# A change to a kernel

A Trainium2 kernel in raw Bass. Each change is traced through the code before it is run; then its result is given, and at the end why.

## The inputs

From the reference program:

~~~python
D_MODEL = 1024
BATCH = 1
SEQ = 256
DEPTH = 1
CTX_LEN = 256
GRID_W = 64
POOL_WINDOWS = (2, 4, 8, 16)
POOL_GROUPS = len(POOL_WINDOWS)
POOL_GROUP_DIM = 128
POOL_WIDTH = POOL_GROUPS * POOL_GROUP_DIM
GLA_HEADS = 4
GLA_DK = D_MODEL // 2
GLA_DV = D_MODEL
GLA_HK = GLA_DK // GLA_HEADS
GLA_HV = GLA_DV // GLA_HEADS
GLA_GATE_RANK = 16
GLA_GATE_NORMALIZER = 16.0
GLA_CHUNK = 64
N_BRANCHES = 2
IN_WIDTHS = (POOL_WIDTH, GLA_DK, GLA_DK, GLA_DV, GLA_DV, N_BRANCHES * D_MODEL, 2 * GLA_GATE_RANK)
IN_SPLITS = tuple(int(s) for s in np.cumsum(IN_WIDTHS)[:-1])
D_IN = int(sum(IN_WIDTHS))
N_GROUPS = 4
EXPERTS_PER_GROUP = 8
N_EXPERTS = N_GROUPS * EXPERTS_PER_GROUP
TOP_K_IN_GROUP = 2
D_EXPERT = D_MODEL // 2
MOD_CHUNKS = 6
EPS = 1e-6
DEPTH_2 = 2
CHUNK = 64
RMS_EPS = 1e-6
DN_WIDTH = D_MODEL // 2
DN_DHEAD = 128
DN_HEADS = DN_WIDTH // DN_DHEAD
DN_CONV = 4
SA_WIDTH = D_MODEL // 4
SA_DHEAD = 64
SA_HEADS = SA_WIDTH // SA_DHEAD
SA_DKV = SA_DHEAD
IDX_HEADS = 4
def setup_inputs(seed=0):
    out = dict(first_inputs(seed))
    for name, value in second_inputs(seed + 1).items():
        if name != "x":
            out[name + "_2"] = value
    return out
def setup_inputs(seed=0):
    import zlib
    import numpy as np
    out = dict(_drawn_inputs(seed))
    spreads = {}
    factors = {'router_grp_b': 8.0,
     'router_exp_b': 4.342,
     'hg_lb_2': 8.0,
     'hg_norm_2': 10.397,
     'gla_onorm_g': 2.914,
     'dn_norm_2': 5.892,
     'g_ffn_post_2': 3.044}
    for name, (base, spread) in spreads.items():
        noise = np.random.default_rng([zlib.crc32(name.encode()), seed]).standard_normal(out[name].shape)
        drawn = base * np.exp(spread * noise) if base else spread * noise
        out[name] = jnp.asarray(drawn.astype(out[name].dtype))
    for name, factor in factors.items():
        out[name] = (out[name] * factor).astype(out[name].dtype)
    return out
~~~

## The kernel

This version passes the check below. Parts that the changes do not touch are left out, as marked.

~~~python
from contextlib import ExitStack
import numpy as np
import concourse.bass as bass
from concourse import mybir
ALU = mybir.AluOpType
ACT = mybir.ActivationFunctionType
F32 = mybir.dt.float32
I32 = mybir.dt.int32
AX = mybir.AxisListType
P = 128
D = 1024
T = 256
KT = D // P
TT = T // P
# ... lines 15 to 31 left out
SLOTS = 64
FEW = 32
FIXED, LARGE = 8, 8
VISITS, GATHERS = 16, 12
PAIRS = N_EXP // 2
# ... lines 37 to 107 left out
    offs, arrs, at = {}, [], 0
# ... lines 109 to 126 left out
    at = 0
# ... lines 128 to 132 left out
def build(nc, W, out):
    offs, _ = constants()
    ctx = ExitStack()
    with ctx:
# ... lines 137 to 157 left out
        xT = sb("xT", [P, KT, T])
# ... lines 159 to 172 left out
        PS = ctx.enter_context(nc.psum_tensor("PS", [P, 8, 512], F32))
# ... lines 174 to 184 left out
        ml = [sem(f"expert_in{i}") for i in range(6)]
        w1_read, w3_read, y_full = sem("w1_read"), sem("w3_read"), sem("y_full")
# ... lines 187 to 192 left out
        def S(name):
            return sem(name)
# ... lines 195 to 197 left out
            def bank(self, pe, key):
                b = self.banks[len(self.at) % len(self.banks)]
                if bank_uses[b]:
                    pe.wait_ge(psum_free[b], bank_uses[b])
                bank_uses[b] += 1
                units_done[0] += 1
                self.at[(self.layer, key)] = (units_done[0], b, bank_uses[b])
                return b
# ... lines 206 to 221 left out
        ph1, ph2, ph3 = Phase(range(1, 8)), Phase(range(4, 8)), Phase([4, 5, 6, 7, 0, 1, 2, 3])
        def th(t):
            return slice(t * P, (t + 1) * P)
# ... lines 225 to 362 left out
        ytok = A2.take(D)
        PT = A2.take(T)
        hid_few = hid.rearrange("p f s -> p (f s)")[:, 0:4 * SLOTS].rearrange("p (f s) -> p f s", f=4)
# ... lines 366 to 404 left out
        sc3 = A3.take(KT, T)
# ... lines 406 to 506 left out
        g2b = A3.view[:, 15360:15360 + KT * P].rearrange("p (k c) -> p k c", k=KT)
# ... lines 508 to 518 left out
        at = 0
# ... lines 520 to 559 left out
        MOD_SLABS = ((0, 1), (2, 3), (4, 5), (6, 7))
        for n, after in enumerate((("u", 0), ("gate", 0), ("gate", 1), ("gate", 3))):
            ks = MOD_SLABS[n]
# ... lines 563 to 591 left out
        LATE_BASE = loaded1[1] + 32 * (T // FEW)
# ... lines 593 to 621 left out
        def _(pe):
# ... lines 623 to 651 left out
            def modulation(h, ns):
                for n in ns:
                    src, arrived, count = first_place(h, n)
                    pe.wait_ge(arrived, count)
                    for k in range(2):
                        for j in range(4):
                            last = mm(PS[32 * j:32 * (j + 1), 0, T * h:T * (h + 1)], csil[:, 2 * n + k, :],
                                      src[:, k, j // 2, (j % 2) * T:(j % 2 + 1) * T],
                                      start=(n == 0 and k == 0), stop=(n == FIRST_PIECES - 1 and k == 1),
                                      skip_group_check=True)
# ... lines 662 to 859 left out
            for h in range(GH):
                for n, group in enumerate(KV_UNITS):
# ... lines 862 to 876 left out
                for t in range(TT):
                    place = slice(t * 256, (t + 1) * 256)
                    mm(PS[:, b, place], scT[:, h, t, :], vtok[:, 2 + t, h * 256:(h + 1) * 256], start=(t == 0),
                       stop=False, skip_group_check=True)
                    for d in range(2):
                        for c in (2 * t, 2 * t + 1):
# ... lines 883 to 885 left out
                            last = mm(PS[r, b, place], qd[:, d, h, c * CH:(c + 1) * CH], st, start=False,
                                      stop=(c == NCH - 1 and d == 1), skip_group_check=True)
# ... lines 888 to 914 left out
            def out_steps(step):
                for j in range(2):
# ... lines 917 to 921 left out
                    elif step == "two":
# ... lines 923 to 944 left out
                    for i in range(2):
                        for k in range(4):
                            last = mm(PS[:, ph1.place((bank, "wo", j)), th(i)], w4[:, k, th(i)], b4[:, k, :],
                                      start=(step in ("one", "two", "five") and i == 0 and k == 0),
                                      stop=(step in ("two", "four", "three") and i == 1 and k == 3), skip_group_check=True)
# ... lines 950 to 984 left out
            def clear(banks):
                for z in banks:
                    mm(PS[:, z, :], ytok[:, 0:P], ytok[:, 0:512], start=True, stop=True)
# ... lines 988 to 992 left out
            mm(PS[:, b, 0:32], C("before"), m32[0][:, 0], start=True, stop=False, skip_group_check=True)
            for o in (32, 64):
                mm(PS[:, b, o:o + 32], C("ones"), m32[0][:, 0], start=False, stop=False, skip_group_check=True)
            clear(range(2, 3))
            pe.wait_ge(S("routing"), 2)
            mm(PS[:, b, 64:96], C("ones"), m32[0][:, 1], start=False, stop=False, skip_group_check=True)
            mm(PS[:, b, 32:64], C("before"), m32[0][:, 1], start=False, stop=True, skip_group_check=True).then_inc(psum_full, 1)
            clear(range(3, 4))
            rounds = pe.alloc_register("rounds")
# ... lines 1002 to 1009 left out
            def scatter(f):
                return mm(PS[:, f // 2, (f % 2) * T:(f % 2 + 1) * T], ytok[:, f * P:(f + 1) * P], PT,
                          start=False, stop=False, skip_group_check=True)
            def expert_slab(s, k):
                return ring[:, s, :].rearrange("p (k n) -> p k n", k=k)
            def weight_rows(e, j, k, spare):
# ... lines 1016 to 1019 left out
                return expert_slab(2 * j + e, KT)[:, k, :]
# ... lines 1021 to 1026 left out
            def visit(i, m, spare, first=False):
# ... lines 1028 to 1030 left out
                for j in range(2):
                    for e in range(2):
                        if j and e and spare:
                            pe.wait_ge(lent_in, i * 8 * len(fourth_parts) + LENT_BASE)
                        elif j and e:
                            pe.wait_ge(ml[3], i * 8 + 8)
                        elif j and spare:
                            pe.wait_ge(wm[2], i * 8 + SPARE_W3_BASE)
                        elif j:
                            pe.wait_ge(ml[2], i * 8 + 8)
                        elif spare:
                            pe.wait_ge(wm[e], i * 8 + SPARE_BASE[e])
                        else:
                            pe.wait_ge(ml[e], i * 8 + 8)
# ... lines 1045 to 1054 left out
                    last.then_inc(w3_read if j else w1_read, 1)
                if not first:
                    pe.wait_ge(S("y_lo"), i - 1)
                    pe.wait_ge(S("y_hi"), i - 1)
# ... lines 1059 to 1064 left out
                if not first:
                    for f in range(KT):
                        last = scatter(f)
# ... lines 1068 to 1071 left out
                for e in range(2):
                    pe.wait_ge(ml[4 + e], i * 16)
                if spare:
                    pe.wait_ge(early_half, loaded1[2] + 64)
                for n, f in [(n, f) for f in range(4) for n in range(2)] if first else [(n, f) for n in range(2) for f in range(4)]:
                    for e in range(2):
                        last = mm(PS[e * SLOTS:(e + 1) * SLOTS, 6 + n, :], hid[:, f, e * SLOTS:(e + 1) * SLOTS],
                                  expert_slab(4 + e, 4)[:, f, n * 512:(n + 1) * 512], start=(f == 0), stop=(f == 3))
                    if first and f == 1 and n:
                        last.then_inc(half_read, 1)
                    if f == 3:
                        last.then_inc(y_full if n else S("y_half"), 1)
            def small_visit(i, m, h, more=True, late=None):
                few = lambda g, e: slice(g * SLOTS + e * FEW, g * SLOTS + (e + 1) * FEW)
# ... lines 1086 to 1088 left out
                for j in range(2):
                    for e in range(2):
                        if j and e and h:
                            pe.wait_ge(lent_in, i * 8 * len(fourth_parts) + LENT_BASE)
                        elif j and e:
                            pe.wait_ge(ml[3], i * 8 + 8)
                        elif j and h:
                            pe.wait_ge(wm[2], i * 8 + SPARE_W3_BASE)
                        elif j:
                            pe.wait_ge(ml[2], i * 8 + 8)
                        elif h:
                            pe.wait_ge(wm[e], i * 8 + SPARE_BASE[e])
                        else:
                            pe.wait_ge(ml[e], i * 8 + 8)
                        if j and h == 0 and e == 0:
                            pe.wait_ge(S("pt_ready"), m - 1)
                        for k in range(KT):
                            for g in range(2):
                                last = mm(PS[few(g, e), 4 + j, 0:256], hg[:, k, few(h, e)],
                                          weight_rows(e, j, k, h)[:, g * 256:(g + 1) * 256],
                                          start=(k == 0), stop=(k == KT - 1))
                    last.then_inc(w3_read if j else w1_read, 1)
                pe.wait_ge(S("y_lo"), i - 1)
                pe.wait_ge(S("y_hi"), i - 1)
                if h == 0:
                    for f in range(KT // 2):
                        scatter(f)
                elif more:
# ... lines 1117 to 1124 left out
                if h == 0:
                    for f in range(KT // 2, KT):
                        last = scatter(f)
                    last.then_inc(S("scattered"), 1)
                else:
                    weights_turn(m)
                pe.wait_ge(S("hid_ready"), i)
# ... lines 1132 to 1149 stand in the diff
                    ph2.freed(pe, ("h2t", 1, g))
                gather(m0)
                for key in (("route", 1), "rank"):
                    ph2.freed(pe, key)
                pe.wait_ge(S("rounds_ready"), 1)
                pe.reg_load(rounds, rounds_i[0:1, 0:1])
                visit(i0, m0, False, first=True)
                with pe.Fori(0, 3) as p:
                    visit(pe.snap(r * VISITS + p * 2 + 2), pe.snap(r * GATHERS + p * 2 + 2), True)
                    visit(pe.snap(r * VISITS + p * 2 + 3), pe.snap(r * GATHERS + p * 2 + 3), False)
                visit(pe.snap(r * VISITS + 8), pe.snap(r * GATHERS + 8), True)
                with pe.Fori(0, 3) as q:
                    m = pe.snap(r * GATHERS + q + 9)
                    small_visit(pe.snap(r * VISITS + q * 2 + 9), m, 0)
                    small_visit(pe.snap(r * VISITS + q * 2 + 10), m, 1)
                m9 = pe.snap(r * GATHERS + GATHERS)
                small_visit(pe.snap(r * VISITS + 15), m9, 0)
                i9 = pe.snap(r * VISITS + 16)
                pe.wait_ge(S("rounds_ready"), 2)
                late = pe.value_load(late_halves[0:1, 0:1], min_val=LATE_BASE + 64 - 32 * (T // FEW), max_val=LATE_BASE + 32)
# ... lines 1170 to 1192 stand in the diff
                pe.wait_ge(ll[i % 3], total3[i % 3] * ph3.layer + loads3[i])
                return ring[:, i % 3, 0:k * n].rearrange("p (k n) -> p k n", k=k)
            def by_feature(w, key, c0, ntile, rhs, K=KT):
                for g in range(0, ntile, 2):
                    tiles(ph3, (key, g // 2), [(half(i), lambda k, f=g + i: w[:, k, c0 + f * P:c0 + (f + 1) * P], rhs)
# ... lines 1198 to 1203 left out
            def turn(key, parts):
                b = ph3.bank(pe, key)
                for i, v in enumerate(parts):
                    last = nc.tensor.transpose(PS[:, b, i * P:(i + 1) * P], v, C("ident"))
                last.then_inc(psum_full, 1)
            for l in range(LAYERS):
# ... lines 1210 to 1229 left out
                def key_part(b, t):
                    for k in range(KT):
                        last = mm(PS[:, b, th(t)], w[:, k, BK0 - BQ0:TOK0], ready[t](k), start=(k == 0), stop=(k == KT - 1))
                    if t:
                        last.then_inc(psum_full, 1)
# ... lines 1235 to 1240 stand in the diff
                query_part(b_bq, w, 0, range(1))
                if l:
                    tail_sums[0]()
                query_part(b_bq, w, 0, range(1, 2))
                w_qi = slab3("bi", n=T)
# ... lines 1246 to 1263 left out
                for t in range(TT):
                    pairs_by_rows("is", qi, kii, t)
# ... lines 1266 to 1271 left out
                def mix_step(unit, step):
# ... lines 1273 to 1279 left out
                    elif step == "two":
                        w4, b4 = raw(0, 1), rows(1, 0)
                    elif step == "five":
# ... lines 1283 to 1285 left out
                    elif step == "six":
# ... lines 1287 to 1290 left out
                    elif step == "seven":
                        pe.wait_ge(S("held_copied"), mix_held(unit, "six"))
                        w4, b4 = mix_sums[unit][0], mix_rows[2]
                    elif step == "three":
# ... lines 1295 to 1300 left out
                    for i in range(2):
                        for k in range(4):
                            last = mm(PS[:, ph3.place((bank, unit)), th(i)], w4[:, k, th(i)], b4[:, k, :],
                                      start=(step in ("one", "two", "five") and i == 0 and k == 0),
                                      stop=(step in ("two", "three", "four") and i == 1 and k == 3), skip_group_check=True)
# ... lines 1306 to 1319 left out
                for i, m in enumerate(("incl", "blk")):
# ... lines 1321 to 1336 left out
                for g in range(4):
                    pe.wait_ge(S("qkv_steps"), due("qkv_steps", g // 2 + 1))
                    tiles(ph3, ("l2", g), [(half(i), lambda k: C("ones"), lambda k, f=2 * g + i: sc3[:, f, :])
# ... lines 1340 to 1435 left out
                for n in range(NCH):
# ... lines 1437 to 1463 left out
                    elif n == 1:
# ... lines 1465 to 1469 left out
                for par, ns in ((0, (0, 2)), (1, (1,))):
                    tiles(ph3, ("hS", par), [
# ... lines 1472 to 1474 left out
                        for j, n in enumerate(ns) for i in range(2)], 1)
# ... lines 1476 to 1478 left out
                for i in range(DNH):
                    for n in range(NCH):
                        o, r_ = (TT * i + n // 2) * CH, chunk(n % 2)
                        mm(PS[:, b_oa[n % 2], o:o + CH], u[r_, n // 2, i, :], QK[r_, i, n // 2, :],
                           start=(i == 0 and n < 2), stop=False, skip_group_check=True)
                for i in range(DNH):
                    for n in range(1, NCH):
                        o = (TT * i + n // 2) * CH
                        last = mm(PS[:, b_oa[n % 2], o:o + CH], Sd[n - 1][:, i, :], eG[:, i, n * CH:(n + 1) * CH],
                                  start=False, stop=(i == DNH - 1 and n >= NCH - 2), skip_group_check=True)
# ... lines 1489 to 1494 left out
                def attended(j, tiles_):
                    w = slab3("out", j)
                    for i in tiles_:
                        for k in (4, 5):
                            mm(PS[:, b_out[j], th(i)], w[:, k, th(i)], cat[:, k, th(0)], start=(i == 0 and k == 4), stop=False,
                               skip_group_check=True)
# ... lines 1501 to 1503 left out
                for g in range(2):
                    for i in range(2):
                        last = mm(PS[:, b_oam[g], half(i)], C("ones"), sc3[:, 2 * g + i, :], start=True, stop=True)
# ... lines 1507 to 1509 left out
                for i in range(2):
                    for n in range(1, NCH):
                        o = (i * TT + n // 2) * CH
                        mm(PS[:, b_oc[n % 2], o:o + CH], Sh[:, n - 1, i, :], eB[:, i, n * CH:(n + 1) * CH],
                           start=(i == 0 and n <= 2), stop=False, skip_group_check=True)
# ... lines 1515 to 1618 left out
                for j in range(FIRST_SUMMED, FFT // 2):
# ... lines 1620 to 1627 left out
                    if j == 3 and l + 1 == LAYERS:
                        pe.wait_ge(S("x_new"), due("x_new", 4))
                        for g in range(2):
                            turn(("xt", g), [xT[:, 4 * g + k, th(1)] for k in range(4)])
# ... lines 1632 to 1640 left out
                def down_product(name, s):
# ... lines 1642 to 1647 left out
                    elif name == "four":
                        w4, b4 = down_quarter(s, 1, 1), down_tokens(s, 4)
                    elif name == "three":
# ... lines 1651 to 1655 left out
                    for i in range(4):
                        for k in range(2):
                            last = mm(PS[:, b, th(i)], w4[:, k, th(i)], b4[:, k, :], start=(s == 0 and i == 0 and k == 0),
                                      stop=(s == DOWN_SUMMED - 1 and i == 3 and k == 1), skip_group_check=True)
                    last.then_inc(S("sum_products"), 1)
                for name, s in order[[n for n, _ in enumerate(order) if order[n] == ("one", "d0")][0]:]:
# ... lines 1662 to 1675 left out
                def out_turned(t, g, b):
                    pe.wait_ge(S("x_new"), due("x_new", 5 + 2 * t + g))
                    for k in range(4):
                        last = nc.tensor.transpose(PS[:, b, th(k)], xT[:, 4 * g + k, th(t)], C("ident"))
# ... lines 1680 to 1698 left out
            def scaled_turned(ks):
                pe.wait_ge(S("f_scaled"), ks[-1] // 2 + 1)
                for k in ks:
                    last = nc.tensor.transpose(PS[:, b_ft[k // 4], th(k % 4)], fT[:, k, th(1)], C("ident"))
                return last
            def token_sums(ks):
                pe.wait_ge(S("sq_f"), due("sq_f", 9 + ks[-1] // 2))
                for k in ks:
# ... lines 1707 to 1714 left out
        def _(sp):
            early = offs["one"][0] + 1
            sp.dma_start(cst[:, 0:early], W["consts"][:, 0:early]).then_inc(consts_in, 16)
            for s, name in enumerate(("ctx", "x")):
# ... lines 1719 to 1726 left out
            def key_half(h):
                ks = slice(KT // 2 * h, KT // 2 * (h + 1))
                sp.dma_start(slot(0)[:, ks], SL1[0][2][:, ks]).then_inc(wl[0] if h else first_keys_in, 16)
# ... lines 1730 to 1732 left out
            for n in range(FIRST_PIECES):
                if n == 2:
                    ph1.read(sp, ("xT", 3))
# ... lines 1736 to 1738 left out
            for i, (name, j, src) in enumerate(SL1[1:], 1):
                if i < 3:
                    sp.wait_ge(S("mod_read"), 2 * i)
                else:
# ... lines 1743 to 1754 left out
                    elif SL1[i - 3][0:2] in SEVEN:
                        sp.wait_ge(S("sum_products"), seven_products(SL1[i - 3][0:2], 7))
                        sp.wait_ge(S("weights_summed"), seven_sums(SL1[i - 3][0:2], 4))
                    elif SL1[i - 3][0] == "mod":
# ... lines 1759 to 1772 left out
            def fetch(s, src, k):
                sp.dma_start(ring[:, s, :].rearrange("p (k n) -> p k n", k=k), src).then_inc(ml[s], 16)
# ... lines 1775 to 1811 left out
            rounds = sp.value_load(rounds_i[0:1, 0:1], min_val=1, max_val=T // FEW)
            visits = sp.snap(rounds * PAIRS)
# ... lines 1814 to 1818 left out
            def refill(v, spare, now, following):
                sp.wait_ge(w1_read, v)
# ... lines 1821 to 1825 left out
                sp.wait_ge(w3_read, v)
                second_matrices_to_come(spare, following)
                sp.wait_ge(y_full, v)
# ... lines 1829 to 1837 left out
            def first_refill(now, following):
# ... lines 1839 to 1841 left out
                sp.wait_ge(w1_read, 1)
                for e in range(2):
                    fetch_half(e, source("moe_w1", following[e]), 1, ml[e])
                sp.wait_ge(w3_read, 1)
# ... lines 1846 to 1849 left out
                sp.wait_ge(y_full, 1)
                for e in range(2):
                    fetch_half(4 + e, source("moe_w2", now[e]), 1, ml[4 + e])
            def late_refill(v, n, now, following):
# ... lines 1854 to 1858 left out
                sp.wait_ge(w3_read, v)
# ... lines 1860 to 1862 left out
                sp.wait_ge(y_full, v)
                if n == 2:
                    for part in range(2):
                        for e in range(2):
                            fetch_half(4 + e, source("moe_w2", now[e]), part, late_half if part else ml[4 + e])
# ... lines 1868 to 1874 left out
            sp.sem_inc(late_half, 32 * (T // FEW))
# ... lines 1876 to 1878 left out
            with sp.Fori(1, sp.snap(rounds * (PAIRS // 2) - 2)) as q:
                for n in range(2):
                    v = sp.snap(q * 2 + 1 + n)
                    refill(v, n == 1, expert_pair(v), expert_pair(sp.snap(q * 2 + 2 + n)))
            sp.wait_ge(S("rounds_ready"), 2)
            lv = sp.value_load(late_visit[0:1, 0:1], min_val=PAIRS - 3, max_val=T // FEW * PAIRS - 3)
            for n in range(3):
                v = sp.snap(lv + n)
                late_refill(v, n, expert_pair(v), expert_pair(sp.snap(lv + n + 1)) if n < 2 else None)
# ... lines 1888 to 1897 stand in the diff
                        if before in last_unit3:
                            ph3.read(sp, last_unit3[before])
                        elif SL3[before][0] in MIXED:
                            sp.wait_ge(S("sum_products"), mix_at(SL3[before][0], MIX_ORDER[SL3[before][0]][6]))
                        elif SL3[before][0] == "up":
# ... lines 1903 to 1905 left out
                        elif SL3[before][1] < DOWN_SUMMED:
# ... lines 1907 to 1912 left out
                    for q, (wn, r0, r1, c0, c1, o) in enumerate(parts):
# ... lines 1914 to 1928 left out
        def _(act):
# ... lines 1930 to 1939 left out
            for n, (dst, src) in enumerate(PARAMS[0:N_FIRST]):
# ... lines 1941 to 1945 left out
            act.sem_inc(S("silu_c"), 1)
            log_exp_table()
            act.wait_ge(x_in, 32)
            A(xn[:, 0, 0, :], xraw[:, 0, 0, :], ACT.Square, accum_out=token_rstd[:, 0:1])
            A(xn[:, 1, 0, :], xraw[:, 1, 0, :], ACT.Square, accum_out=token_rstd[:, 2:3]).then_inc(S("squares"), 1)
# ... lines 1951 to 1977 left out
            for n, (bank, at, tile, j) in enumerate((("vA", 1, 0, 0), ("vD", 5, 2, 1), ("vA", 7, 0, 1))):
# ... lines 1979 to 2045 left out
            for h in range(GH):
# ... lines 2047 to 2050 left out
                A(osq[h], by_tile, ACT.Square).then_inc(psum_free[b], 1)
# ... lines 2052 to 2055 left out
            def seven_copies(key):
                n = SEVEN.index(key)
                for m, (bank, product, dst) in enumerate((("A", 1, seven_place(key, 0, 0)), ("A", 3, seven_place(key, 0, 1)),
# ... lines 2059 to 2078 left out
            def squares_of_x1(t):
                for j in range(2):
                    act.wait_ge(S("x1_new"), 2 * t + j + 1)
                    A(h2n[:, 4 * j:4 * j + 4, th(t)], xT[:, 4 * j:4 * j + 4, th(t)], ACT.Square).then_inc(S("sq2"), 1)
# ... lines 2083 to 2104 left out
            rounds = act.alloc_register("rounds")
            def gathered_low(i):
                act.wait_ge(S("gathered"), act.snap(i * 2 - 1))
                A(hg[:, 0:4, :], PS[:, 6, :].rearrange("p (k s) -> p k s", k=4), ACT.Copy).then_inc(S("hg_lo"), 1)
            def visit(i, m):
                act.wait_ge(w1_read, i)
# ... lines 2111 to 2114 left out
                act.wait_ge(S("y_half"), i)
                A(ytok[:, 0:512], PS[:, 6, :], ACT.Copy).then_inc(S("y_lo"), 1)
            def small_visit(i, m, h, more=True):
                rows = slice(h * SLOTS, (h + 1) * SLOTS)
                act.wait_ge(w1_read, i)
# ... lines 2120 to 2123 left out
                A(hid_few.rearrange("p f s -> p (f s)"), PS[:, 4, 0:256], ACT.Copy).then_inc(S("hid_ready"), 1)
                act.wait_ge(S("y_half"), i)
                A(ytok[rows, 0:512], PS[rows, 6, :], ACT.Copy).then_inc(S("y_lo"), 1)
            with act.Fori(0, rounds) as r:
                gathered_low(act.snap(r * GATHERS + 1))
                act.wait_ge(S("rounds_ready"), 1)
                act.reg_load(rounds, rounds_i[0:1, 0:1])
                with act.Fori(0, 8) as p:
                    visit(act.snap(r * VISITS + p + 1), act.snap(r * GATHERS + p + 1))
                with act.Fori(0, 3) as q:
                    m = act.snap(r * GATHERS + q + 9)
                    small_visit(act.snap(r * VISITS + q * 2 + 9), m, 0)
                    small_visit(act.snap(r * VISITS + q * 2 + 10), m, 1)
                m9 = act.snap(r * GATHERS + GATHERS)
# ... lines 2138 to 2153 stand in the diff
                ph3.layer = l
                def rs3(view, n, key, width=T):
                    b = ph3.read(act, key)
                    return rsqrt_mean(view, n, PS[:, b, 0:width], b, lambda e: ph3.freed(e, key))
                def rs3_all(view, parts):
                    for i, (n, key) in enumerate(parts):
# ... lines 2160 to 2182 left out
                for t in range(TT):
                    for par in range(2):
                        if t:
                            act.wait_ge(S("relu_used"), due("relu_used", par + 1))
                        evac(("is", t, par), relu[:, par], ACT.Relu)
# ... lines 2188 to 2204 left out
                for q_ in range(2):
# ... lines 2206 to 2208 left out
                    A(sc3[:, four, :], cs[:, four, :], ACT.Square).then_inc(S("qkv_steps"), 1)
# ... lines 2210 to 2281 left out
                A(sc3[:, 0:4, :], cat[:, 0:4, :], ACT.Square).then_inc(S("mixer_squares"), 1)
# ... lines 2283 to 2286 left out
                A(sc3[:, 6:8, :], cat[:, 6:8, :], ACT.Square).then_inc(S("mixer_squares"), 1)
                rs3(fT[:, 4:6, :].rearrange("p k t -> p (k t)"), 64, "ocm", 512).then_inc(S("oam_ready"), 1)
                def squares_of(key, t, parts):
                    b = ph3.read(act, key)
                    A(fsq[:, parts, th(t)], PS[:, b, :].rearrange("p (k c) -> p k c", c=P), ACT.Square)\
                        .then_inc(S("sq_f"), 1)
                def squares_of_down(g, t):
                    act.wait_ge(S("first_copied"), due("first_copied", 4 * t + g + 1))
                    A(fsq[:, 2 * g:2 * g + 2, th(t)], fT[:, 2 * g:2 * g + 2, th(t)], ACT.Square).then_inc(S("sq_f"), 1)
                def squares_of_x(n, t):
                    for i in range(2):
                        act.wait_ge(S("x_new"), due("x_new", n + i))
                        A(sc3[:, 4 * i:4 * i + 4, th(t)], xT[:, 4 * i:4 * i + 4, th(t)], ACT.Square)\
# ... lines 2300 to 2375 left out
                for g in range(4):
                    if g == 3 and l + 1 == LAYERS:
# ... lines 2378 to 2380 left out
                        act.sem_inc(S("out_copied"), 1)
# ... lines 2382 to 2390 left out
        def _(dve):
# ... lines 2392 to 2400 left out
            def x_copied(kps):
                for kp in kps:
                    b = ph1.read(dve, ("xT", kp))
                    V.tensor_copy(xT[:, 2 * kp:2 * kp + 2, :], PS[:, b, :].rearrange("p (k t) -> p k t", k=2))\
# ... lines 2405 to 2610 left out
            for h in range(GH):
# ... lines 2612 to 2632 left out
                elif h == 1:
# ... lines 2634 to 2685 left out
            dve.sem_inc(S("og_ready"), 1)
# ... lines 2687 to 2705 left out
            def out_weight_sums(j, ns):
                i, to = where1[("wo", j)], out_weights[j]
                (a11, a12), (a21, a22) = [[seven_quarter(("wo", j), v, k) for k in range(2)] for v in range(2)]
                for n in ns:
                    if n == 1:
                        dve.wait_ge(wl[i % 3], before1[i % 3] + 16 * (i // 3 + 1))
                    elif n % 2 == 0:
# ... lines 2713 to 2724 left out
            for j in range(2):
# ... lines 2726 to 2734 left out
                late = seven_place(unit, 1, 1)
                V.tensor_tensor(late, late, gates(10 + o)[:, :, th(1)], ALU.mult)
# ... lines 2737 to 2750 left out
            def x1_part(step, j):
# ... lines 2752 to 2757 left out
                for i in range(2):
                    k = 4 * j + 2 * v + i
                    ins = V.scalar_tensor_tensor(xT[:, k, th(t)], PS[:, b, th(i)], mod(2, 0, k), xT[:, k, th(t)],
                                                 ALU.mult, ALU.add)
                ins.then_inc(S("fourth_read") if step in READS else psum_free[b], 1)
            def x1_done(t, j):
# ... lines 2764 to 2768 left out
                dve.sem_inc(S("x1_new"), 1)
# ... lines 2770 to 2774 left out
            def h2_norm(t):
                dve.wait_ge(S("rstd2_ready"), t + 1)
                for k in range(KT):
                    V.scalar_tensor_tensor(h2n[:, k, th(t)], xT[:, k, th(t)], ada[:, 2, k:k + 1], rstd2[:, th(t)],
# ... lines 2779 to 2809 left out
            V.memset(ytok[:, 0:512], 0.0).then_inc(S("zeroed"), 1)
# ... lines 2811 to 2827 left out
            dve.sem_inc(S("route_arg"), 1)
# ... lines 2829 to 2840 left out
            V.tensor_scalar(many, PS[:, b, 64 + FIXED:96], float(FEW), None, ALU.is_gt)
# ... lines 2842 to 2853 left out
            def spread(v, four):
                return v[:, :, four].unsqueeze(3).broadcast_to([P, TT, 4, FEW])
            def masks_of_four(four):
                V.tensor_tensor(by_four(sel), C("iota")[:, 0:FEW].unsqueeze(1).unsqueeze(1).broadcast_to([P, TT, 4, FEW]),
# ... lines 2858 to 2867 left out
            link(V.tensor_tensor(m1[6], m1[5], m1[3], ALU.mult))
            link(V.tensor_tensor(m32[5], m32[2], m1[5].unsqueeze(2).broadcast_to([P, TT, N_EXP]), ALU.mult))
            link(V.tensor_tensor(m32[6], m32[4], m1[6].unsqueeze(2).broadcast_to([P, TT, N_EXP]), ALU.mult))
            link(V.tensor_tensor(weights_at[:, :, 0:FIXED], m32[5][:, :, 0:FIXED], m32[6][:, :, 0:FIXED], ALU.add))
            V.tensor_scalar(ranks, m32[7], -1.0, None, ALU.add)
            V.tensor_tensor(weights, m32[5], m32[6], ALU.add).then_inc(S("rounds_ready"), 1)
            dve.wait_ge(S("rounds_ready"), 1)
            rounds = dve.value_load(rounds_i[0:1, 0:1], min_val=1, max_val=T // FEW)
            dve.sem_inc(S("scattered"), 1)
            across = lambda v: v.unsqueeze(1).broadcast_to([P, sorted_n, sorted_n])
            along = lambda v: v.unsqueeze(2).broadcast_to([P, sorted_n, sorted_n])
            def places(r):
                V.tensor_tensor(order_at, across(key[:, 0:sorted_n]), along(key[:, 0:sorted_n]), ALU.is_gt)\
                    .then_inc(S("rank_steps"), 1)
                dve.wait_ge(S("rank_steps"), dve.snap(r * 4 + 1))
                V.tensor_reduce(place_of[:, 0:sorted_n], order_at, AX.X, ALU.add).then_inc(S("rank_steps"), 1)
                dve.wait_ge(S("rank_steps"), dve.snap(r * 4 + 2))
# ... lines 2885 to 2893 left out
            def gathered_high(m):
                dve.wait_ge(S("gathered"), dve.snap(m * 2))
                V.tensor_copy(hg[:, 4:8, :], PS[:, 7, :].rearrange("p (k s) -> p k s", k=4)).then_inc(S("hg_hi"), 1)
            def hidden(i):
                dve.wait_ge(S("s1_ready"), i)
                dve.wait_ge(w3_read, i)
                V.tensor_tensor(hidt.rearrange("p (k q) -> p q k", k=4), s1.rearrange("p (q k) -> p q k", k=4),
                                PS[:, 5, :].rearrange("p (q k) -> p q k", k=4), ALU.mult).then_inc(S("hidt_ready"), 1)
            def hidden_few(i):
                dve.wait_ge(S("s1_ready"), i)
                dve.wait_ge(w3_read, i)
# ... lines 2905 to 2907 left out
            def weights_turned(m):
                dve.wait_ge(S("pt_turned"), m)
                dve.wait_ge(S("scattered"), m)
                V.tensor_copy(PT, PS[:, 5, 0:T]).then_inc(S("pt_ready"), 1)
            def y_high(i, to=slice(0, P), src=slice(0, P)):
                dve.wait_ge(y_full, i)
                V.tensor_copy(ytok[to, 512:1024], PS[src, 7, :]).then_inc(S("y_hi"), 1)
# ... lines 2915 to 2922 left out
            def four(i0, m, following):
# ... lines 2924 to 2927 left out
                if following is not None:
# ... lines 2929 to 2931 left out
                if following is not None:
                    gathered_high(m + 1)
                weights_turned(m)
                if following is not None:
# ... lines 2936 to 2938 left out
            with dve.Fori(0, rounds) as r:
                m0 = dve.snap(r * GATHERS + 1)
# ... lines 2941 to 2943 left out
                with dve.Fori(0, FIXED // 2 - 1) as p:
                    pair(dve.snap(r * VISITS + p + 1), dve.snap(r * GATHERS + p + 1), bass.ds(p * 2 + 2, 2), masks, weigh)
                dve.wait_ge(S("routing"), 4)
                with dve.Fori(0, LARGE // 2) as p:
                    pair(dve.snap(r * VISITS + p + FIXED // 2), dve.snap(r * GATHERS + p + FIXED // 2),
                         bass.ds(p * 2 + FIXED, 2), masks, weigh)
                pair(dve.snap(r * VISITS + 8), dve.snap(r * GATHERS + 8), slice(first_few, first_few + 4),
                     masks_of_four, weigh_four)
                with dve.Fori(0, 3) as q:
                    four(dve.snap(r * VISITS + q * 2 + 9), dve.snap(r * GATHERS + q + 9), bass.ds(q * 4 + first_few + 4, 4))
                four(dve.snap(r * VISITS + 15), dve.snap(r * GATHERS + GATHERS), None)
                V.tensor_scalar(ranks_at[:, :, 0:first_few], ranks_at[:, :, 0:first_few], -float(SLOTS), None, ALU.add)\
                    .then_inc(S("rank_steps"), 1)
                V.tensor_scalar(ranks_at[:, :, first_few:], ranks_at[:, :, first_few:], -float(FEW), None, ALU.add)\
# ... lines 2958 to 2967 stand in the diff
                                                 ALU.mult, ALU.add)
                    if k % 4 == 3:
                        ins.then_inc(S("x2_new"), 1)
            v2 = lambda v: v.rearrange("p (j t) -> p j t", j=2)
            for l in range(LAYERS):
                ph3.layer = l
                def norm(name, t, at):
                    a = row_at(ROWS_B, name)
                    for k in range(KT):
                        V.scalar_tensor_tensor(hT[:, k, th(t)], xT[:, k, th(t)], colsL[:, at, a + k:a + k + 1], rs[:, th(t)],
                                               ALU.mult, ALU.mult).then_inc(S("h_ready3"), 1)
                if l == 0:
                    for t in range(TT):
                        dve.wait_ge(S("x2_new"), 2 * t + 2)
                        dve.wait_ge(S("rs0_ready"), t + 1)
                        for k in range(KT):
                            V.scalar_tensor_tensor(hT[:, k, th(t)], xT[:, k, th(t)], gmix[:, k:k + 1], rs[:, th(t)],
# ... lines 2985 to 3021 left out
                def index_scores(t):
                    n = 0
                    for par in range(2):
                        ph3.freed(dve, ("is", t, par))
# ... lines 3026 to 3051 left out
                dve.sem_inc(S("conv_ready"), 1)
# ... lines 3053 to 3057 left out
                dve.sem_inc(S("Gc_ready"), 1)
# ... lines 3059 to 3070 left out
                dve.sem_inc(S("conv_ready"), 1)
# ... lines 3072 to 3105 left out
                dve.sem_inc(S("conv_ready"), 1)
# ... lines 3107 to 3110 left out
                dve.sem_inc(S("MT_ready"), 1)
# ... lines 3112 to 3118 left out
                def mix_add(unit, n):
# ... lines 3120 to 3123 left out
                    if bank:
# ... lines 3125 to 3128 left out
                        dve.sem_inc(S("fourth_read"), 1)
# ... lines 3130 to 3134 left out
                for t in range(TT):
# ... lines 3136 to 3140 left out
                    dve.sem_inc(S("kvb_ready"), 1)
# ... lines 3142 to 3176 left out
                for t in range(TT):
# ... lines 3178 to 3181 left out
                    dve.sem_inc(S("kvb_ready"), 1)
                for lv in range(1, 6):
# ... lines 3184 to 3193 left out
                    if l == 0 and lv < 5:
                        dve.wait_ge(S("rsf_ready"), 1)
                        for k in (2 * lv - 2, 2 * lv - 1):
                            ins = V.scalar_tensor_tensor(xT[:, k, :], xT[:, k, :], colA("final_norm_g", k), rsf, ALU.mult,
# ... lines 3198 to 3205 left out
                for v_, size in enumerate((64, 32, 16)):
# ... lines 3207 to 3219 left out
                def levels_scaled(levels):
                    flat = lambda v: v.rearrange("p i t -> p (i t)")
                    for side, v in enumerate((cq, kc)):
# ... lines 3223 to 3428 left out
                def whole(t):
                    for g in range(4):
# ... lines 3431 to 3435 left out
                        dve.sem_inc(S("first_copied"), 1)
# ... lines 3437 to 3449 left out
            for g in range(4):
                if g == 3:
# ... lines 3452 to 3454 left out
                    dve.sem_inc(S("out_copied"), 1)
# ... lines 3456 to 3460 left out
                dve.sem_inc(S("first_copied"), 1)
# ... lines 3462 to 3473 left out
        def _(pool):
# ... lines 3475 to 3484 left out
            nc.gpsimd.tensor_tensor(gmix, gf, colsL[:, 0, 0:KT], ALU.mult).then_inc(S("g2_ready"), 1)
            nc.gpsimd.tensor_scalar(g2e, g2e, EPS, None, ALU.add).then_inc(S("g2_ready"), 1)
# ... lines 3487 to 3503 left out
            pool.sem_inc(S("routing"), 1)
            pool.wait_ge(S("g2_ready"), 3)
            nc.gpsimd.tensor_copy(g2b, g2e.unsqueeze(2).broadcast_to([P, KT, P])).then_inc(S("g2_ready"), 1)
            for t in range(TT):
                for i in range(2):
                    pool.wait_ge(S("sq3"), 2 * t + i + 1)
# ... lines 3510 to 3512 left out
                    pool.sem_inc(S("part_sums"), 1)
# ... lines 3514 to 3613 left out
~~~

## The check

Each version is built for the chip and then run in the instruction-level simulator with its race detector on. The run must end, and the outputs must be finite and agree with the reference within bounds. A version can fail by a data race, a semaphore race, a deadlock, NaN or inf, wrong values, a read of memory that it has not written, or a refusal by the build. The simulator fills memory that was never written with NaN and refuses most reads of bytes that still belong to an earlier tile.

## Change 1, to the kernel above

~~~diff
--- before.py
+++ after.py
@@ -1132,18 +1132,19 @@
                 if h and more:
                     pe.wait_ge(S("hg_lo"), m + 1)
                     pe.wait_ge(S("hg_hi"), m + 1)
-                for f in range(4):
-                    if f == 0:
-                        for e in range(2):
-                            pe.wait_ge(ml[4 + e], i * 16)
-                    elif f == 2 and late is not None:
+                for e in range(2):
+                    pe.wait_ge(ml[4 + e], i * 16)
+                in_turn = [(f, n) for f in range(4) for n in range(2)]
+                if late is not None:
+                    in_turn[4:] = [(f, n) for n in range(2) for f in (2, 3)]
+                for at, (f, n) in enumerate(in_turn):
+                    if at == 4 and late is not None:
                         pe.wait_ge(late_half, late)
-                    for n in range(2):
-                        for e in range(2):
-                            last = mm(PS[few(1 - h if n else h, e), 6 + n, :], hid_few[:, f, e * FEW:(e + 1) * FEW],
-                                      expert_slab(4 + e, 4)[:, f, n * 512:(n + 1) * 512], start=(f == 0), stop=(f == 3))
-                        if f == 3:
-                            last.then_inc(y_full if n else S("y_half"), 1)
+                    for e in range(2):
+                        last = mm(PS[few(1 - h if n else h, e), 6 + n, :], hid_few[:, f, e * FEW:(e + 1) * FEW],
+                                  expert_slab(4 + e, 4)[:, f, n * 512:(n + 1) * 512], start=(f == 0), stop=(f == 3))
+                    if f == 3:
+                        last.then_inc(y_full if n else S("y_half"), 1)
             with pe.Fori(0, rounds) as r:
                 i0, m0 = pe.snap(r * VISITS + 1), pe.snap(r * GATHERS + 1)
                 for g in range(2):
@@ -1170,23 +1171,25 @@
                 small_visit(i9, m9, 1, more=False, late=pe.snap(late + r * 32))
                 pe.wait_ge(S("y_lo"), i9)
                 pe.wait_ge(S("pt_ready"), m9)
-                for f in range(KT):
-                    if f == 4:
-                        pe.wait_ge(S("y_hi"), i9)
-                    last = scatter(f)
-                    if f == 3:
-                        last.then_inc(S("moe_lo"), 1)
+                for t in range(TT):
+                    for f in range(KT):
+                        if t == 0 and f == 4:
+                            pe.wait_ge(S("y_hi"), i9)
+                        o = (f % 2) * T + t * P
+                        last = mm(PS[:, f // 2, o:o + P], ytok[:, f * P:(f + 1) * P], PT[:, th(t)], start=False, stop=False,
+                                  skip_group_check=True)
+                        if t == 0 and f % 4 == 3:
+                            last.then_inc(S("moe_lo"), 1)
                 last.then_inc(S("scattered"), 1)
             pe.wait_ge(S("g2_ready"), 4)
-            for t in range(TT):
-                b = ph3.bank(pe, ("entry", t))
+            b_entry = [ph3.bank(pe, ("entry", t)) for t in range(TT)]
+            def entry_sums(t):
                 for k in range(KT):
                     if k % 4 == 0:
                         pe.wait_ge(S("sq3"), 2 * t + k // 4 + 1)
-                    last = mm(PS[:, b, 0:P], g2b[:, k, :], sc3[:, k, th(t)], start=(k == 0), stop=(k == KT - 1))
+                    last = mm(PS[:, b_entry[t], 0:P], g2b[:, k, :], sc3[:, k, th(t)], start=(k == 0), stop=(k == KT - 1))
                 last.then_inc(psum_full, 1)
-                if t == 0:
-                    pe.wait_ge(S("x2_new"), 4)
+            entry_sums(0)
             half = lambda i: slice(i * T, (i + 1) * T)
             def slab3(name, j=0, k=KT, n=512):
                 i = where3[(name, j)]
@@ -1235,6 +1238,9 @@
                 b_qi = ph3.bank(pe, ("qi", 0))
                 b_key = ph3.bank(pe, "keys")
                 key_part(b_key, 0)
+                if l == 0:
+                    entry_sums(1)
+                    pe.wait_ge(S("x2_new"), 4)
                 b_tk = ph3.bank(pe, "tk")
                 token_part(b_tk, 0)
                 b_bq = ph3.bank(pe, ("bq", 0))
@@ -1888,10 +1894,10 @@
             for l in range(LAYERS):
                 ph3.layer = l
                 for i, (name, j, parts) in enumerate(SL3):
-                    if l == 0 and i in (0, 2):
-                        sp.wait_ge(w3_read if i else w1_read, visits)
-                        if i:
-                            sp.sem_inc(S("g2_ready"), 1)
+                    if l == 0 and i == 0:
+                        sp.wait_ge(w1_read, visits)
+                        sp.wait_ge(w3_read, visits)
+                        sp.sem_inc(S("g2_ready"), 1)
                     if l or i >= 3:
                         before = (i - 3) % len(SL3)
                         ph3.layer = l - (i < 3)
@@ -2138,16 +2144,21 @@
                 small_visit(act.snap(r * VISITS + 15), m9, 0)
                 small_visit(act.snap(r * VISITS + 16), m9, 1, more=False)
             log_exp_table()
-            for t in range(TT):
-                for i in range(2):
-                    act.wait_ge(S("x2_new"), 2 * t + i + 1)
-                    A(sc3[:, 4 * i:4 * i + 4, th(t)], xT[:, 4 * i:4 * i + 4, th(t)], ACT.Square).then_inc(S("sq3"), 1)
             ph3.layer = 0
-            for t in range(TT):
+            def entry_squares(t, i):
+                act.wait_ge(S("x2_new"), 2 * t + i + 1)
+                A(sc3[:, 4 * i:4 * i + 4, th(t)], xT[:, 4 * i:4 * i + 4, th(t)], ACT.Square).then_inc(S("sq3"), 1)
+            def entry_root(t):
                 b = ph3.read(act, ("entry", t))
                 A(rs[:, th(t)], PS[:, b, 0:P], ACT.Ln, scale=1.0 / D, bias=C("eps_squared")).then_inc(psum_free[b], 1)
                 ph3.freed(act, ("entry", t))
                 A(rs[:, th(t)], rs[:, th(t)], ACT.Exp, scale=-0.5).then_inc(S("rs0_ready"), 1)
+            entry_squares(0, 0)
+            entry_squares(0, 1)
+            entry_squares(1, 0)
+            entry_root(0)
+            entry_squares(1, 1)
+            entry_root(1)
             v2 = lambda v: v.rearrange("p (j t) -> p j t", j=2)
             half = lambda i: slice(i * T, (i + 1) * T)
             for l in range(LAYERS):
@@ -2958,10 +2969,12 @@
                     .then_inc(S("rank_steps"), 1)
                 dve.wait_ge(S("rank_steps"), dve.snap(r * 4 + 4))
                 masks(slice(0, 2))
-            dve.wait_ge(S("moe_lo"), rounds)
+            dve.wait_ge(S("moe_lo"), dve.snap(rounds * 2 - 1))
             for t in range(TT):
                 for k in range(KT):
                     if t == 0 and k == 4:
+                        dve.wait_ge(S("moe_lo"), dve.snap(rounds * 2))
+                    elif t and k == 0:
                         dve.wait_ge(S("scattered"), dve.snap(rounds * GATHERS + 1))
                     o = (k % 2) * T + t * P
                     ins = V.scalar_tensor_tensor(xT[:, k, th(t)], PS[:, k // 2, o:o + P], mod(5, 0, k), xT[:, k, th(t)],
~~~

### Trace

1. The hunks in order.
- PE `small_visit`: when `late` is given, the last eight products run as (f,n) = (2,0),(3,0),(2,1),(3,1). Banks 6 and 7, `late_half`, `y_half`, `y_full`.
- PE round end: the scatter is split by token tile `t`. Banks 0 to 3, `moe_lo` now twice a round, `scattered`. `b_entry` is taken up front and only `entry_sums(0)` runs here. The PE wait `x2_new >= 4` leaves this place.
- PE layer loop: `entry_sums(1)` and `x2_new >= 4` follow `key_part(b_key, 0)` when `l == 0`.
- SP: the wait on `w3_read` and the `g2_ready` increment move to `i == 0`, where the wait on `w1_read` already was.
- ACT: squares and roots are interleaved. `x2_new`, `sq3`, `psum_free`, `rs0_ready`.
- DVE: waits on `moe_lo` at `2*rounds-1` and `2*rounds`, and the `scattered` wait moves to `t == 1, k == 0`.

2. Hunk 1. Without `late` the order is the old one. With `late`, positions 0 to 3 are (0,0),(0,1),(1,0),(1,1), and `late_half` is waited at position 4, before the first f = 2 product. Each bank still gets f = 0,1,2,3 with `start=(f == 0)`. `y_half` rides on (3,0), the last write of bank 6, after which PE writes only bank 7. `y_full` rides on (3,1). Each fires once, so ACT's read of bank 6 is clean.

3. Hunk 2, what is written. With T = 256 and P = 128, `o = (f % 2) * T + t * P`:
- t = 0: f = 0 writes bank 0 columns 0:128, f = 1 bank 0 256:384, f = 2,3 bank 1, f = 4,5 bank 2, f = 6,7 bank 3.
- t = 1: f = 0 writes bank 0 128:256, f = 1 bank 0 384:512, and so on through bank 3.

The two passes cover what the eight `scatter(f)` calls covered, `PT[:, th(t)]` matches the columns, and `start=False` is kept. The sums are right. All outputs span `PS[:, ...]`, 128 partitions, so all four quadrants.

4. `moe_lo` counts. It is incremented at t = 0, f = 3 and at t = 0, f = 7. For rounds = 1 it reads 1, then 2; for round r it reads 2r+1, then 2r+2. DVE waits for `rounds * 2 - 1` and `rounds * 2`, both reached only in the last round. `scattered` is still one increment on the last matmul (t = 1, f = 7), so `rounds * GATHERS + 1` holds. The two `moe_lo` increments are on different instructions of one engine, and matmuls complete in program order, so each wait has a single increment that meets it.

5. Does DVE read a bank PE is still writing? Old code: `moe_lo` fired after f = 3, when banks 0 and 1 were finished. DVE read banks 0 and 1 (k = 0..3) while PE wrote only banks 2 and 3, and `scattered` guarded k = 4. The banks were disjoint.

New code, rounds = 1:
- PE finishes t = 0, f = 3 and `moe_lo` = 1. DVE starts `scalar_tensor_tensor(..., PS[:, k // 2, o:o + P], ...)` with k = 0: bank 0, 0:128, then k = 1: bank 0, 256:384, then k = 2,3 in bank 1.
- PE waits on `y_hi`, writes banks 2 and 3, and `moe_lo` = 2.
- PE goes into t = 1, f = 0: bank 0, 128:256. Between t = 0, f = 7 and this matmul the printed loop has no wait at all, since the `y_hi` wait is under `t == 0`.
- At t = 0, k = 4..7 DVE reads banks 2 and 3 after `moe_lo >= 2`, while PE's t = 1, f = 4..7 write those banks.

Nothing that DVE increments (`x2_new` at k = 3 and k = 7) is waited for by PE before these eight matmuls. `scattered` holds DVE only at `t and k == 0`. So eight DVE reads and eight PE writes share banks 0 to 3, in all quadrants, with no order between them.

6. Do disjoint columns save it? The bytes differ: t = 0 reads 0:128 and 256:384, t = 1 writes 128:256 and 384:512. The Trainium skill, "PSUM — Partial Sum Buffer", states that two engines on one bank and quadrant at once collide even at disjoint columns, that the hardware does not arbitrate, and that guards must go by bank and quadrant, not by address. The pair is therefore a bank conflict. The time overlap is also near certain for the later banks. DVE's reads of banks 2 and 3 are released at `moe_lo` = 2, four matmuls before PE returns to bank 2, and its four reads of banks 0 and 1 may still be running when PE re-enters bank 0.

7. Removed PE wait `x2_new >= 4`. It kept phase 3 units off banks 0 to 3 until DVE had read them. `ph3` cycles [4,5,6,7,0,1,2,3], so the entries take 4 and 5, and the next two calls take 6 and 7. If only `b_qi` and `b_key` come before the new wait, `b_tk` (bank 0) comes after it and is safe. The lines before `b_qi` are left out, so a further `ph3.bank` call there cannot be excluded from print.

8. Deadlock in hunks 3 and 5? `key_part(b_key, 0)` needs tile 0 normed, which needs `rs0_ready >= 1`.
- ACT order: squares (0,0),(0,1),(1,0) need `x2_new` 1,2,3; DVE gives these after `scattered`, without PE's later work.
- `entry_root(0)` needs `entry_sums(0)`, which needs `sq3 >= 2`, already given.
- DVE norms t = 0 on `x2_new >= 2` and `rs0_ready >= 1`.
- `entry_sums(1)` needs `sq3 >= 4`, from `entry_squares(1, 1)`, which follows `entry_root(0)` and needs `x2_new >= 4`.

The chain has no cycle in the printed lines. On `psum_full` numbering, entry 0 is unit 1 and entry 1 is unit 2. `key_part(b, 0)` does not increment (`if t:`), so `entry_sums(1)` stays the second increment as far as the printed lines show.

9. Hunk 4. SP now waits for both counts to reach `visits` before the loads of i = 0, 1 and 2, which is stricter than before. `w3_read` reaches `visits` inside the expert loop, independent of phase 3 loads. The `g2_ready` increment still follows the `w3_read` wait and is still made once, so Pool's wait for 3 and PE's for 4 are met by the same increments.

10. Weighing. Hunks 1, 4 and 5 close on their own lines, and steps 7 and 8 show no fault in print. The fault found is in steps 5 and 6: PE's t = 1 scatter into banks 0 to 3 is unordered against DVE's t = 0 reads of the same banks, on every input, at the end of the last round, and before anything in step 7 is reached. The remaining doubt is whether the detector judges PSUM by bank or by byte; the check names bank conflicts as races. The forecast is a data race in the form of a PSUM bank conflict.

Verdict before the run: it fails with a data race (chance of passing: 14 in 100).

### Result

The version failed with a data race.

~~~text
PsumBankConflict: PSUM bank conflict (core 0): DVE READ(PS) and the earlier PE WRITE(PS) both use PSUM bank 0, partitions 0-31, and nothing orders them: the earlier instruction is PE instruction #2438 and engine DVE is only synchronized with PE instructions through #2432.
Prior Instruction I-2425 :  PE Matmult out=[dt.float32@PS_set+384:[[4096, 128], [1, 128]]] in=[dt.float32@arena_set+9856:[[22100, 128], [1, 128]], dt.float32@arena_set+8832:[[22100, 128], [1, 128]]] start_tensor_calc=False stop_tensor_calc=False tile_size=(128, 128) tile_position=(0, 0) 
Current Instruction I-10477 : DVE TensorScalarPtr wait:S[moe_lo]>=R[DVE_tmp_10474] out=[dt.float32@xT_set:[[2048, 128], [1, 128]]] in=[dt.float32@PS_set:[[4096, 128], [1, 128]], dt.float32@mods_set+80:[[96, 128], [1, 1]], dt.float32@xT_set:[[2048, 128], [1, 128]]] op0=AluOpType.mult reverse0=False op1=AluOpType.add reverse1=False apply_transpose=False is_tensor_scalar_addr=False is_scalar_tensor_tensor=True is_tensor_tensor_scan=False negate_second_output=False 
~~~

## Trying a fix

Step 5 found it. PE's I-2425 writes `PS` at 384, the product of t = 1, f = 1, as PE instruction #2438; DVE's I-10477 reads `PS` at 0, t = 0, k = 0, released by `moe_lo`, synchronized only through #2432. Bank 0 must be finished before that release.

~~~diff
--- before.py
+++ after.py
@@ -1172,13 +1172,10 @@
                 pe.wait_ge(S("y_lo"), i9)
                 pe.wait_ge(S("pt_ready"), m9)
-                for t in range(TT):
-                    for f in range(KT):
-                        if t == 0 and f == 4:
-                            pe.wait_ge(S("y_hi"), i9)
-                        o = (f % 2) * T + t * P
-                        last = mm(PS[:, f // 2, o:o + P], ytok[:, f * P:(f + 1) * P], PT[:, th(t)], start=False, stop=False,
-                                  skip_group_check=True)
-                        if t == 0 and f % 4 == 3:
-                            last.then_inc(S("moe_lo"), 1)
+                for f in range(KT):
+                    if f == 4:
+                        pe.wait_ge(S("y_hi"), i9)
+                    last = scatter(f)
+                    if f == 3:
+                        last.then_inc(S("moe_lo"), 1)
                 last.then_inc(S("scattered"), 1)
             pe.wait_ge(S("g2_ready"), 4)
@@ -2970,10 +2967,8 @@
                 dve.wait_ge(S("rank_steps"), dve.snap(r * 4 + 4))
                 masks(slice(0, 2))
-            dve.wait_ge(S("moe_lo"), dve.snap(rounds * 2 - 1))
+            dve.wait_ge(S("moe_lo"), rounds)
             for t in range(TT):
                 for k in range(KT):
                     if t == 0 and k == 4:
-                        dve.wait_ge(S("moe_lo"), dve.snap(rounds * 2))
-                    elif t and k == 0:
                         dve.wait_ge(S("scattered"), dve.snap(rounds * GATHERS + 1))
                     o = (k % 2) * T + t * P
~~~

`moe_lo` now comes once a round, when banks 0 and 1 are finished, and `scattered` guards DVE's first read of banks 2 and 3, so the two engines share no bank. The rest of the change stays: the late product order, the split entry sums with the moved `x2_new` wait, the SP hunk, and the interleaved squares and roots. The risk is a second fault there, in the moved `x2_new` wait or in unit numbering at left-out lines; step 7 could not exclude it. Chance of passing: 77 in 100.

The patched version passed the check.

The run confirms that the bank conflict is gone and that no second fault showed in the simulator; the patched version was not run on a chip. The patch cures the fault. It gives up the scatter split by token tile: DVE's t = 0 reads of banks 2 and 3 again wait for the whole scatter. The other hunks stay and passed together with it, so none is proven alone.

## Why change 1 failed

The rule is in the Trainium skill, "PSUM — Partial Sum Buffer": two engines in one bank and quadrant at once collide even at disjoint columns, raising an error and corrupting reads. Before the change, `scatter(f)` wrote both token tiles and had finished banks 0 and 1 before `moe_lo` fired, and `scattered` guarded the rest. A chip has this hazard wherever the accesses overlap in time (not run).

The trace in hindsight. The verdict before the run was right. Step 5 found the cause and step 6 applied the bank and quadrant rule. Step 6's count holds: four matmuls (t = 1, f = 0 to 3) run between the second `moe_lo` and the return to bank 2. Step 8 is wrong in "DVE gives these after `scattered`": in the failing version `x2_new` 1 and 2 come from t = 0, before the `scattered` wait at `t and k == 0`, and of the three only 3 follows it; the chain still has no cycle. Step 8's "unit 1" and "unit 2" hold only when counted from the start of phase 3: `units_done[0]` is one count for all phases, and the earlier phases have already raised it; the order of the two entries stands. Step 10 says that the check names bank conflicts as races, but the printed check does not mention them. The message settles step 10's doubt: between two engines the detector judges by bank and quadrant, not by byte. Steps 7 and 8 rested partly on left-out lines; the patched version keeps the `b_entry` line, the moved `x2_new` wait and the split entry sums, and it passed in the simulator.

To carry over. When a matmul loop over PSUM is reordered so that a reader is released earlier, list by bank and quadrant, not by column, every write PE still issues after each increment. Each one that shares a bank and quadrant with a released read must be ordered: either it completes before the increment that releases the read, or PE waits for the read before it issues the write.
